# A change to a kernel

A Trainium2 kernel in Tile. Each change is traced through the code before it is run; then its result is given, and at the end why.

## The inputs

From the reference program:

~~~python
D_MODEL = 2048
BATCH = 1
SEQ = 256
DEPTH = 1
DEC_BATCH = 8
DEC_SEQ = 1
PAST_LEN = 2048
PAGE_SIZE = 128
HGRN_WIDTH = D_MODEL // 2
HGRN_HEAD_DIM = 128
HGRN_HEADS = HGRN_WIDTH // HGRN_HEAD_DIM
HGRN_CHUNK = 16
S5_WIDTH = D_MODEL - HGRN_WIDTH
S5_GROUP = 16
S5_GROUPS = S5_WIDTH // S5_GROUP
S5_STATE = 64
FFN_HIDDEN = -(-8 * D_MODEL // (3 * 256)) * 256
IN_PROJ_WIDTH = 4 * HGRN_WIDTH + S5_WIDTH + 2 * D_MODEL
RMS_EPS = 1e-6
kernel_name = 'hgrn2_s5_gated_hybrid_step'
_drawn_inputs = setup_inputs
def setup_inputs(seed: int = 0) -> dict:
    key = jax.random.key(seed)
    ks = jax.random.split(key, 26)
    nrm = jax.random.normal
    L, D, hw, sw = DEPTH, D_MODEL, HGRN_WIDTH, S5_WIDTH
    G, N, P = S5_GROUPS, S5_STATE, S5_GROUP
    inp = {}
    inp['x_prompt'] = nrm(ks[0], (BATCH, SEQ, D), jnp.float32)
    inp['x_sample'] = nrm(ks[1], (DEC_BATCH, DEC_SEQ, D), jnp.float32)
    inp['state_hgrn'] = 0.3 * nrm(ks[2], (L, DEC_BATCH, HGRN_HEADS, HGRN_HEAD_DIM, HGRN_HEAD_DIM), jnp.float32)
    inp['state_s5_re'] = 0.1 * nrm(ks[3], (L, DEC_BATCH, G, N), jnp.float32)
    inp['state_s5_im'] = 0.1 * nrm(ks[4], (L, DEC_BATCH, G, N), jnp.float32)
    inp['lb_logits'] = 0.1 * nrm(ks[5], (L + 1, hw), jnp.float32)
    inp['norm1_g'] = 1.0 + 0.02 * nrm(ks[6], (L, D), jnp.float32)
    inp['w_in'] = nrm(ks[7], (L, D, IN_PROJ_WIDTH), jnp.float32) * D ** -0.5
    inp['hgrn_norm_g'] = 1.0 + 0.02 * nrm(ks[8], (L, hw), jnp.float32)
    inp['s5_lam_re'] = -0.5 + 0.01 * nrm(ks[9], (L, G, N), jnp.float32)
    inp['s5_lam_im'] = (math.pi * jnp.arange(N, dtype=jnp.float32))[None, None, :] + 0.01 * nrm(ks[10], (L, G, N), jnp.float32)
    inp['s5_log_dt'] = jax.random.uniform(ks[11], (L, G), jnp.float32, math.log(1e-3), math.log(1e-1))
    inp['s5_B_re'] = nrm(ks[12], (L, G, N, P), jnp.float32) * (2 * P) ** -0.5
    inp['s5_B_im'] = nrm(ks[13], (L, G, N, P), jnp.float32) * (2 * P) ** -0.5
    inp['s5_C_re'] = nrm(ks[14], (L, G, P, N), jnp.float32) * N ** -0.5
    inp['s5_C_im'] = nrm(ks[15], (L, G, P, N), jnp.float32) * N ** -0.5
    inp['s5_D'] = nrm(ks[16], (L, sw), jnp.float32)
    inp['w_s5_glu'] = nrm(ks[17], (L, sw, 2 * sw), jnp.float32) * sw ** -0.5
    inp['w_proj_a'] = nrm(ks[18], (L, hw, D), jnp.float32) * hw ** -0.5
    inp['w_proj_b'] = nrm(ks[19], (L, sw, D), jnp.float32) * sw ** -0.5
    inp['w_out'] = nrm(ks[20], (L, D, D), jnp.float32) * D ** -0.5
    inp['norm2_g'] = 1.0 + 0.02 * nrm(ks[21], (L, D), jnp.float32)
    inp['w_ffn_up'] = nrm(ks[22], (L, D, 2 * FFN_HIDDEN), jnp.float32) * D ** -0.5
    inp['w_ffn_down'] = nrm(ks[23], (L, FFN_HIDDEN, D), jnp.float32) * FFN_HIDDEN ** -0.5
    inp['final_norm_g'] = 1.0 + 0.02 * nrm(ks[24], (D,), jnp.float32)
    return inp
def setup_inputs(seed=0):
    import zlib
    import numpy as np
    out = dict(_drawn_inputs(seed))
    spreads = {}
    factors = {'hgrn_norm_g': 8.0,
     's5_lam_re': 4.736,
     's5_C_re': 2.929,
     's5_C_im': 2.877,
     'norm2_g': 3.941,
     'final_norm_g': 2.819}
    for name, (base, spread) in spreads.items():
        noise = np.random.default_rng([zlib.crc32(name.encode()), seed]).standard_normal(out[name].shape)
        drawn = base * np.exp(spread * noise) if base else spread * noise
        out[name] = jnp.asarray(drawn.astype(out[name].dtype))
    for name, factor in factors.items():
        out[name] = (out[name] * factor).astype(out[name].dtype)
    return out
~~~

## The kernel

This version passes the check below. Parts that the changes do not touch are left out, as marked.

~~~python
import math
from contextlib import ExitStack
import concourse.bass as bass
import concourse.tile as tile
from concourse import mybir
from concourse._compat import with_exitstack
from concourse.masks import make_identity
F32 = mybir.dt.float32
F32R = mybir.dt.float32r
I32 = mybir.dt.int32
AF = mybir.ActivationFunctionType
ALU = mybir.AluOpType
MUL, ADD, SUB = ALU.mult, ALU.add, ALU.subtract
PSUM = bass.MemoryType.PSUM
DRAM = bass.MemoryType.DRAM
P = 128
D = 2048
NP = 256
NS = 8
NT = NP + NS
KD = D // P
HW = 1024
FF = 5632
NFF = FF // P
EPS = 1e-6
UK = 4
UN = 256
NRAW = 4
NSPL = 3
LATE = 130.0
# ... lines 31 to 37 stand in the diff
    t = ap.rearrange("p (n a) -> p a n", a=2) if len(ap.shape) == 2 else ap.rearrange("p j (n a) -> p j a n", a=2)
    return t
def lying(ap):
    return ap.rearrange("p (a n) -> p a n", a=2) if len(ap.shape) == 2 else ap.rearrange("p j (a n) -> p j a n", a=2)
def moving(ap):
    return ap.rearrange("p (a n) -> p n a", a=2)
def bc(ap, axis, n):
    shape = list(ap.shape)
    shape.insert(axis, n)
    return ap.unsqueeze(axis).broadcast_to(shape)
@with_exitstack
def hybrid_step(ctx: ExitStack, tc: tile.TileContext, x_prompt, x_sample, state_hgrn, state_s5_re,
                state_s5_im, lb_logits, norm1_g, w_in, hgrn_norm_g, s5_lam_re, s5_lam_im, s5_log_dt,
# ... lines 51 to 54 left out
    PE, V, S, G = nc.tensor, nc.vector, nc.scalar, nc.gpsimd
    ctx.enter_context(tc.manual_schedule())
    clk = {"pe": 0.0, "v": 0.0, "a": 0.0, "g": 0.0, "q": 0.0}
    st = {"dma": 0, "split": 0, "mm": 0, "slot": 0, "cur": None, "hurry": False, "table": None}
    wrote, read, rings, who = {}, {}, {}, {}
    def name_of(ap):
        t = ap.tensor
        n = t.name
        if n not in who:
            who[n] = None
            tag, meta = getattr(t, "tag", None), getattr(t, "tag_meta", None)
            bufs = getattr(meta, "bufs", None)
# ... lines 67 to 73 left out
    def run(e, ns, out, ins, late=0.0):
        t = clk[e]
        names = [name_of(a) for a in ins if isinstance(a, bass.AP)]
        o = name_of(out)
        for n in names:
            if not (e == "pe" and who[n] == "pe"):
                t = max(t, wrote.get(n, 0.0) + LATE)
        if who[o] != e:
            t = max(t, wrote.get(o, 0.0) + LATE)
        t = max(t, read.get(o, 0.0))
        t += ns
        clk[e] = t
        for n in names:
            read[n] = max(read.get(n, 0.0), t + late)
        wrote[o] = max(wrote.get(o, 0.0), t + late)
        who[o] = e
        if st["cur"]:
            st["cur"].done = max(st["cur"].done, t + late)
        return t
# ... lines 93 to 97 left out
    def tt(out, a, b, op):
        V.tensor_tensor(out, a, b, op=op)
        return run("v", 70 + 1.04 * size(out), out, (a, b))
    def stt(out, a, s, b, op0, op1):
        V.scalar_tensor_tensor(out, a, s, b, op0=op0, op1=op1)
        return run("v", 70 + 1.04 * size(out), out, (a, s, b))
    def ts(out, a, s1, s2=None, op0=MUL, op1=None):
        if op1 is None:
            V.tensor_scalar(out, a, s1, s2, op0=op0)
        else:
            V.tensor_scalar(out, a, s1, s2, op0=op0, op1=op1)
        return run("v", 70 + 0.6 * size(out), out, (a, s1, s2))
    def vcopy(out, a):
        V.tensor_copy(out, a)
        return run("v", 70 + 0.8 * size(out), out, (a,))
    def scan(out, a, b):
        V.tensor_tensor_scan(out, a, b, 0.0, op0=MUL, op1=ADD)
        return run("v", 70 + 1.04 * size(out), out, (a, b))
    def where(out, m, a):
        V.copy_predicated(out, m, a)
        return run("v", 70 + 1.04 * size(out), out, (out, m, a))
    def act(out, a, f=AF.Copy, **kw):
        S.activation(out, a, f, **kw)
        ns = 94 + 0.84 * size(out)
        if f not in (AF.Copy, AF.Square) and f != st["table"]:
            st["table"] = f
            ns += 1283
        return run("a", ns, out, (a, kw.get("scale"), kw.get("bias")))
    def mm(out, lhsT, rhs, start, stop):
        PE.matmul(out, lhsT, rhs, start=start, stop=stop)
        m = lhsT.shape[-1]
        run("pe", max(24, 0.7 * size(rhs)) if m <= 32 else max(214, 1.7 * size(rhs)), out, (lhsT, rhs))
    def tp(out, a, idn):
        PE.transpose(out, a, idn)
        run("pe", 109, out, (a, idn))
    def gdma(out, a):
        G.dma_start(out, a)
        run("g", 1000, out, (a,), 2500)
    const = ctx.enter_context(tc.tile_pool(name="const", bufs=1))
# ... lines 137 to 140 left out
    dram = ctx.enter_context(tc.tile_pool(name="dram", bufs=1, space=DRAM))
    accp = ctx.enter_context(tc.tile_pool(name="acc", bufs=2, space=PSUM))
    psp = ctx.enter_context(tc.tile_pool(name="ps", bufs=1, space=PSUM))
    free = {k: 0.0 for k in range(4)}
    class Bank:
# ... lines 146 to 149 left out
        def done(self):
            n = name_of(self.t)
            free[self.k] = max(read.get(n, 0.0), wrote.get(n, 0.0))
    def soon(t):
        return st["hurry"] or t <= clk["pe"] + SLACK
    def idle(n):
        return sum(soon(t) for t in free.values()) >= n
    def at_hand(*tiles):
        return all(soon(wrote.get(name_of(t), 0.0)) for t in tiles)
    def banks(n):
        return [Bank() for _ in range(n)]
# ... lines 161 to 171 left out
        for base in {"u": (4096,), "h": (1024, 3072, 2048, 0), "b": (7168,)}[what[0]]:
# ... lines 173 to 187 left out
    def load_to(n):
        while st["dma"] < min(n, len(wl)):
            i = st["dma"]
            k = wl[i].shape[1]
            t = wraw_p.tile([P, UK, UN], F32, tag="raw", name="raw")
            nc.sync.dma_start(t[:, :k], wl[i])
            run("q", 350 * k, t, (), 2000)
            raws[i] = (t, k)
            st["dma"] += 1
# ... lines 197 to 208 left out
        def __init__(self, gen, ahead=0.0):
# ... lines 210 to 226 left out
    def Task(gen, ahead=AHEAD):
        tasks.append(Side(gen, ahead))
    def push_evac(r):
        if hasattr(r, "send"):
            evacs.append(Side(r))
# ... lines 232 to 240 left out
    class X:
# ... lines 242 to 246 left out
        def split(self, a, b, src, scale=None, eng=None):
# ... lines 248 to 251 left out
        def upto(self, b, when):
            for c in range(self.ready, b):
                self.when[c] = when
            self.ready = b
# ... lines 256 to 276 left out
    def gemm(x, k, evac, half=None):
        acc = accp.tile([P, 2, 512], F32, tag="acc", name="acc")
        k0 = 0
        while k0 < k:
            i = st["mm"]
            load_to(i + NRAW + NSPL - 1)
            first = x.make is not None
            split_to(i + (2 if i and first else 1 if first else NSPL))
            advance_evacs()
            hi, lo, n = his.pop(i)
            x.made(k0 + n)
            split_to(i + (2 if first else 0))
            while x.ready < k0 + n:
                if not evac_step(True):
                    run_until(lambda: evacs or x.ready >= k0 + n)
            t = max([wrote[name_of(w)] for w in (hi, lo)] + [x.when[k0 + n - 1]]) + LATE
            if k0 == 0:
                t = max(t, read.get(name_of(acc), 0.0))
            clk["pe"] = max(clk["pe"], t)
            for j in range(2):
                o = acc[:, j, :NT]
                for q in range(n):
                    s = slice(P * j, P * j + P)
                    xhi, xlo = moving(x.hi[:, k0 + q]), moving(x.lo[:, k0 + q])
                    PE.matmul(o, hi[:, q, s], xhi, start=(k0 + q == 0), stop=False)
                    PE.matmul(o, hi[:, q, s], xlo, start=False, stop=False)
                    PE.matmul(o, lo[:, q, s], xhi, start=False, stop=(k0 + q == k - 1))
                clk["pe"] += 339 * n
                for w in (hi, lo):
                    read[name_of(w)] = clk["pe"]
                wrote[name_of(acc)] = clk["pe"]
                if first:
                    x.made(k0 + n + (j + 1) * (n if i == 0 else UK) // 2)
                else:
                    advance()
                if half and k0 + n == k:
                    half(acc[:, :, :NT], j)
            k0 += n
            st["mm"] += 1
        x.make = None
        if not half:
            st["ended"] = (evac, acc[:, :, :NT])
    def advance_evacs():
        if "ended" in st:
            evac, acc = st.pop("ended")
            push_evac(evac(acc))
# ... lines 323 to 325 left out
    def flat(t):
        return t.rearrange("p a c -> p (a c)")
    ident = const.tile([P, P], F32, name="ident")
    make_identity(nc, ident)
    ones = const.tile([P, P], F32, name="ones")
    V.memset(ones, 1.0)
    epst = const.tile([P, 1], F32, name="epst")
    V.memset(epst, EPS)
    warm = const.tile([P, 1], F32, name="warm")
    act(warm, epst, AF.Sqrt)
    gvec = const.tile([P, 80], F32, name="gvec")
# ... lines 337 to 342 stand in the diff
    def rsqrt_small(out, v, t):
        act(out, v, AF.Sqrt)
        V.reciprocal(out, out)
        tt(t, out, out, MUL)
# ... lines 347 to 438 stand in the diff
        pg, = banks(1)
        tp(pg.t[:, :64], gn, ident[:64, :64])
        yield 1
        vcopy(gvec[:, 16:80], pg.t[:, :64])
        pg.done()
        lt = const.tile([P, 4, 8], F32, name="lt")
        tt(lt[:, 0], gvec[:, 64:72], gvec[:, 72:80], ALU.max)
        tt(lt[:, 1], gvec[:, 64:72], lt[:, 0], SUB)
        tt(lt[:, 2], gvec[:, 72:80], lt[:, 0], SUB)
        act(lt[:, 1:3], lt[:, 1:3], AF.Exp)
        yield 2
        tt(lt[:, 3], lt[:, 1], lt[:, 2], ADD)
# ... lines 451 to 457 stand in the diff
    s5p = s5x.enter_context(tc.tile_pool(name="s5", bufs=1, side="right"))
    s5t = s5x.enter_context(tc.tile_pool(name="s5t", bufs=2, side="right"))
    V.memset(u_de[:, :, 0:3, 64:72], 0.0)
    u_st, u_done = {}, set()
    def small(shape, name):
        return s5p.tile(shape, F32, name=name)
    ext = [small([P, 4, 4, 2, 16], f"ext{k}") for k in range(2)]
    CA = [small([P, 4, 4, 2, 16], f"CA{k}") for k in range(2)]
    Kb = small([P, 3, P], "Kb")
    mk = small([P, 4, 64], "mk")
    E = [small([P, 4, 64], f"E{k}") for k in range(2)]
    H = [small([P, 4, 73], f"H{k}") for k in range(2)]
    gmask = small([P, 2], "gmask")
    for t in (*ext, *CA, Kb):
        G.memset(t, 0.0)
    V.memset(mk[:, :, 0], 0.0)
    for k in range(2):
        V.memset(H[k][:, :, 0], 0.0)
    rowg = small([P, 8], "rowg")
    G.memset(rowg, 0.0)
# ... lines 478 to 487 stand in the diff
                stack_u(p)
        return f
    def stack_u(p):
        v = s5t.tile([P, 2, 4, 72], F32, tag="ust", name="ust")
        for s in range(4):
            for n in range(2):
                gdma(v[32 * s:32 * s + 32, n], u_d[p][n, s].rearrange("(b q) c -> q b c", b=4))
        u_st[2 * p], u_st[2 * p + 1] = v[:, 0], v[:, 1]
    def own_exp(out, x, tmp):
# ... lines 497 to 499 left out
        ts(x, x, -88.0, 88.7, ALU.max, ALU.min)
        ts(t, x, 1.44269504088896341, magic, MUL, ADD)
        ts(n, t, magic, None, SUB)
        stt(r, n, -0.693359375, x, MUL, ADD)
        stt(r, n, 2.12194440e-4, r, MUL, ADD)
        ts(p, r, 1.9875691500e-4)
        yield 0
        for c in (1.3981999507e-3, 8.3334519073e-3, 4.1665795894e-2, 1.6666665459e-1, 5.0000001201e-1, 1.0):
            stt(p, p, c, r, ADD, MUL)
        yield 0
        ti = t.bitcast(I32)
        ts(ti, ti, 23, None, ALU.logical_shift_left)
        stt(out, p, 1.0, t, ADD, MUL)
    def sincos(s, c, th, tmp, itmp):
# ... lines 514 to 522 left out
        for k in (8.3321608736e-3, -1.6666654611e-1):
            stt(s, s, k, r2, ADD, MUL)
        stt(s, s, 1.0, r, ADD, MUL)
        yield 0
        ts(c, r2, 2.443315711809948e-5)
        for k in (-1.388731625493765e-3, 4.166664568298827e-2, -0.5):
            stt(c, c, k, r2, ADD, MUL)
        ts(c, c, 1.0, None, ADD)
        yield 0
        q = t.bitcast(I32)
        m, a, b = (itmp[:, k] for k in range(3))
        ts(m, q, 1, None, ALU.bitwise_and)
        vcopy(r, s)
        where(s, m, c)
        where(c, m, r)
        yield 0
        ts(a, q, 2, 30, ALU.bitwise_and, ALU.logical_shift_left)
        ts(b, q, 1, None, ALU.logical_shift_left)
        tt(b, b, q, ALU.bitwise_xor)
        ts(b, b, 2, 30, ALU.bitwise_and, ALU.logical_shift_left)
        tt(s.bitcast(I32), s.bitcast(I32), a, ALU.bitwise_xor)
        tt(c.bitcast(I32), c.bitcast(I32), b, ALU.bitwise_xor)
    def cmul(o_re, o_im, a_re, a_im, b_re, b_im, t1, t2):
        tt(t1, a_re, b_re, MUL)
        tt(t2, a_im, b_im, MUL)
        tt(o_re, t1, t2, SUB)
        tt(t1, a_re, b_im, MUL)
        tt(t2, a_im, b_re, MUL)
# ... lines 551 to 562 stand in the diff
        Cn = s5t.tile([P, 2, 64], F32, tag="Cn", name="Cn")
        for r, (b, c) in enumerate(((s5_B_re, s5_C_re), (s5_B_im, s5_C_im))):
            rows = b[0].rearrange("g n c -> (g n) c")[512 * nt:512 * nt + 512]
            gdma(Bs[:, r], rows.rearrange("(t p) c -> p t c", p=P))
            gdma(Cn[:, r], c[0].rearrange("g c n -> (g c) n")[P * nt:P * nt + P])
# ... lines 568 to 574 stand in the diff
        V.tensor_reduce(gmask[:, 0:1], rowg, axis=mybir.AxisListType.X, op=ADD)
        tp(pt.t[:, :96], pn, ident[:96, :96])
        for r in range(2):
            for a in range(2):
                tp(ph.t[:, r * 256 + a * 128:r * 256 + a * 128 + 128], h0n[:, r, a], ident)
        yield 2
        par = small([P, 3, 32], "par")
        vcopy(flat(par), pt.t[:, :96])
        lr, li, ld = (par[:, k] for k in range(3))
        h0 = small([P, 2, 8, 32], "h0")
        act(h0.rearrange("p r b t -> p (r b t)"), ph.t)
        pt.done()
        ph.done()
        tmp = small([P, 4, 32], "tmp")
        itmp = s5p.tile([P, 3, 32], I32, name="itmp")
        dt, mag, th, cs, sn = (small([P, 32], k) for k in ("dt", "mag", "th", "cs", "sn"))
# ... lines 591 to 598 left out
        Ap = [small([P, 32, 4], f"Ap{k}") for k in range(2)]
        V.memset(Ap[0][:, :, 0], 1.0)
        V.memset(Ap[1][:, :, 0], 0.0)
        t1, t2 = tmp[:, 0], tmp[:, 1]
# ... lines 603 to 668 left out
        cx = small([P, 2, 2, 64], "cx")
# ... lines 670 to 672 left out
        def four(k):
            return s5t.tile([P, 256], F32, tag=f"t{k}", name=f"t{k}")
        for nt in range(8):
# ... lines 676 to 790 left out
            xr, xi = four(1), four(3)
            scan(xr, flat(mk), flat(a1))
            scan(xi, flat(mk), flat(a3))
            xr, xi = (x.rearrange("p (t j) -> p t j", j=64) for x in (xr, xi))
            yield 0
            c1, c2 = (four(q).rearrange("p (t j) -> p t j", j=64) for q in (0, 2))
# ... lines 797 to 800 left out
            c1, c2 = (four(q).rearrange("p (t j) -> p t j", j=64) for q in (0, 2))
# ... lines 802 to 812 left out
            ud = u_de[:, nt]
            mm(yt[:, 0:216], Kb[:, 0], flat(ud[:, 0:3]), True, False)
            mm(yt[:, 72:216], Kb[:, 1], flat(ud[:, 0:2]), False, False)
            mm(yt[:, 144:216], Kb[:, 2], ud[:, 0], False, False)
            for s in range(4):
                for r in range(2):
                    for b in range(4):
                        j = s + 1 if s < 3 else 0
                        rhs = H[r][:, b, 0:72] if s < 3 else H[r][:, b, 1:73]
                        mm(yt[32 * b:32 * b + 32, 72 * s:72 * s + 72], CA[r][:, b, j].rearrange("p g c -> p (g c)"),
# ... lines 823 to 826 left out
            stt(flat(ud), flat(ud), s5d[:, nt:nt + 1], yt[:, 0:288], MUL, ADD)
            yb.done()
        u_done.add("y")
        yield 3
        while not idle(2):
            yield 1
        po, po2 = banks(2)
        for r in range(2):
            tp(po.t[0:32, r * P:r * P + P], hp[:, r], ident)
        for r in range(2):
            for a in range(2):
# ... lines 838 to 846 stand in the diff
        for r, (a, b) in enumerate(((re_prompt, re_sample), (im_prompt, im_sample))):
            gdma(a[0, 0].rearrange("(t g) n -> t (g n)", g=2), fo[:, r])
# ... lines 849 to 854 stand in the diff
    hp1 = hgx.enter_context(tc.tile_pool(name="hg1", bufs=1))
    hp2 = hgx.enter_context(tc.tile_pool(name="hg2", bufs=2))
# ... lines 857 to 870 stand in the diff
    V.memset(qz, 0.0)
    sel = hp1.tile([P, NS], F32, name="sel")
    tt(sel, ident[:, 0:NS], ident[:, 32:32 + NS], ADD)
    tt(sel, sel, ident[:, 64:64 + NS], ADD)
    tt(sel, sel, ident[:, 96:96 + NS], ADD)
    V.memset(q2[:, :, 0:4], 0.0)
    V.memset(k2[:, :, 4:8], 0.0)
    fa = hp1.tile([P, 4, 32], F32, name="fa")
    fr = hp1.tile([P, 4, 32], F32, name="fr")
    V.memset(fa, 0.0)
    V.memset(fr, 0.0)
    for lv, (k, r, a0, a1) in enumerate(((2, 1, 0, 0), (4, 2, 3, 4), (8, 4, 5, 8), (8, 0, 1, 8))):
        V.memset(fr[:, lv].rearrange("p (c k) -> p c k", k=k)[:, :, r], 1.0)
        if a1 > a0:
            V.memset(fa[:, lv].rearrange("p (c k) -> p c k", k=k)[:, :, a0:a1], 1.0)
    hd = [dict() for _ in range(4)]
    def og_evac(p):
        def f(acc):
            if p > 1:
                run_until(lambda: hd[p - 2].get("back", 0) == 2)
# ... lines 891 to 899 stand in the diff
    def f_evac(p):
        def g(acc):
            if p:
                run_until(lambda: "fk" in hd[p - 1])
# ... lines 904 to 910 stand in the diff
                    ts(f[:, j], sg[:, j], omlb[:, n:n + 1], lbt[:, n:n + 1], MUL, ADD)
                hd[p]["f"] = f
            return steps()
        return g
    def q_evac(p):
        def g(acc):
# ... lines 917 to 926 stand in the diff
        def g(acc):
# ... lines 928 to 934 stand in the diff
        d = hd[p]
        while "f" not in d or (p and "s1" not in hd[p - 1]):
            yield 1
        yield 1
        f = d["f"]
        sm = hp2.tile([P, 3, 2, NS], F32, tag="sm", name="sm")
        d["sm"] = sm
        k = hp1.tile([P, 2, NP], F32, tag="k", name="k")
        act(k, f[:, :, 0:NP], AF.Copy, scale=-1.0, bias=1.0)
        g = hp1.tile([P, 2, NP], F32, tag="g", name="g")
        act(g, f[:, :, 0:NP], AF.Ln)
        vcopy(sm[:, 0], f[:, :, NP:NT])
        ts(sm[:, 1], f[:, :, NP:NT], -1.0, 1.0, MUL, ADD)
        d["fk"] = True
        yield 1
        b = hp1.tile([P, 2, NP], F32, tag="b", name="b")
        scan(flat(b), smask, flat(g))
        e1, e2 = (hp1.tile([P, 2, NP], F32, tag=f"e{q}", name=f"e{q}") for q in range(1, 3))
        e3, e4 = g, b
        ch = lambda t: flat(t).rearrange("p (c t) -> p c t", t=16)
# ... lines 955 to 960 left out
        act(e3, g, AF.Exp, scale=-1.0)
# ... lines 962 to 1008 left out
        sc = hp1.tile([P, 4, P], F32, tag="sc", name="sc")
        while not idle(3):
            yield 1
        pkn, *pas = banks(3)
        for j in range(2):
            plv, pdg = pas[j].t[:, 0:2 * P], pas[j].t[:, 2 * P:4 * P]
            for m in range(2):
                c0 = t0 = m * P
                b = 2 * j + m
                tp(pkn.t[:, b * P:b * P + P], k3[:, b], ident)
                mm(pdg[:, c0:c0 + P], kd[:, j, t0:t0 + P], qd[:, j, t0:t0 + P], True, True)
                mm(plv[:, c0:c0 + P], k2f[:, b], q2f[:, b], True, False)
                for a in range(2):
                    mm(plv[64 * a:64 * a + 32, c0 + 64 * a + 32:c0 + 64 * a + 64], k1[:, 2 * b + a], q1[:, 2 * b + a],
                       False, False)
                for a in range(4):
                    s = t0 + 32 * a
                    mm(plv[32 * a:32 * a + 16, c0 + 32 * a + 16:c0 + 32 * a + 32], ku[:, j, s:s + 16],
                       qin[:, j, s + 16:s + 32], False, True)
                yield 1
        yield 1
        for j in range(2):
# ... lines 1031 to 1037 stand in the diff
        act(flat(knat), pkn.t)
        pkn.done()
        while "i" not in d:
            yield 1
        yield 2
        it = d["i"]
        while not idle(2):
            yield 1
        pin, pis = banks(2)
        for j in range(2):
            tp(pis.t[0:NS, j * P:j * P + P], it[:, j, NP:NT], ident)
        for j in range(2):
            for m in range(2):
                c0 = (2 * j + m) * P
                tp(pin.t[:, c0:c0 + P], it[:, j, m * P:m * P + P], ident)
        d["ix"] = True
        yield 2
        isn = hp1.tile([NS, 2 * P], F32, tag="isn", name="isn")
        act(isn, pis.t[0:NS, 0:2 * P])
        gdma(is_d[p], isn)
        d["is"] = True
        inat = hp1.tile([P, 4, P], F32, tag="inat", name="inat")
        act(flat(inat), pin.t)
        pin.done()
        pis.done()
# ... lines 1063 to 1080 left out
    def sample_task(p):
# ... lines 1082 to 1091 left out
        sm = d["sm"]
# ... lines 1093 to 1112 left out
    def back_task(p, j):
# ... lines 1114 to 1124 left out
        po, pm = banks(2)
        inat, sc, s1 = d["inat"], d["sc"], d["s1"]
        rows = pm.t[:, 2 * P + NS:3 * P + NS]
        for i in range(2):
            for b in range(4):
                m = 4 * i + b
                mm(rows[32 * b:32 * b + 32], qz[:, m], d[f"smp{j}"][:, m], i == 0, i == 1)
        o = po.t[:, 0:NT]
        mm(o[:, 0:P], inat[:, 2 * j], sc[:, 2 * j], True, True)
        mm(o[:, P:NP], inat[:, 2 * j + 1], sc[:, 2 * j + 1], True, False)
        mm(o[:, P:NP], s1[:, j], d["q3"][:, j], False, True)
        ro = hp1.tile([P, P], F32, tag="ro", name="ro")
        act(ro, rows)
        yield 1
        mm(o[:, NP:NT], ro, sel, True, True)
        yield 2
        o2 = hp1.tile([P, NT], F32, tag="o2", name="o2")
        act(o2, o, AF.Square)
        yield 2
        mm(pm.t[:, 0:NT], ones, o2, True, True)
        yield 2
        act(o2, pm.t[:, 0:NT], AF.Ln, scale=1.0 / P, bias=epst)
        act(o2, o2, AF.Exp, scale=-0.5)
        yield 1
        t = oaf[:, n]
        stt(t, o, hng[:, n:n + 1], o2, MUL, MUL)
        po.done()
        pm.done()
        tt(t, t, d["og"][:, j], MUL)
        d["back"] = d.get("back", 0) + 1
# ... lines 1155 to 1161 stand in the diff
        Task(front_task(p))
        for j in range(2):
            Task(back_task(p, j))
        Task(sample_task(p))
    tasks.append(tasks.pop(0))
    for what in TURN[1:]:
        for evac in {"u": (u_evac,), "h": (f_evac, og_evac, i_evac, q_evac), "b": (gb_evac,)}[what[0]]:
            gemm(h, KD, evac(int(what[1])))
# ... lines 1170 to 1172 left out
    mgx = ctx.enter_context(ExitStack())
    mg = mgx.enter_context(tc.tile_pool(name="mg", bufs=1))
    mg2 = mgx.enter_context(tc.tile_pool(name="mg2", bufs=2))
    part = mg.tile([P, KD, NT], F32, name="part")
    oa = X(mg.tile([P, 8, NT], F32R, name="oa_hi"), mg.tile([P, 8, NT], F32R, name="oa_lo"))
    def oa_evac():
        for n in range(0, 8, 2):
            yield from oa.split(n, n + 2, oaf[:, n:n + 2])
# ... lines 1181 to 1192 stand in the diff
        gemm(oa, 8, pa_evac(p, sga.pop(p)))
    gate_a(0)
    z = X(mg.tile([P, 8, NT], F32R, name="z_hi"), mg.tile([P, 8, NT], F32R, name="z_lo"))
    def z_task():
        while "y" not in u_done:
            yield 1
        for n in range(8):
            zt = mg2.tile([P, NT], F32, tag="zt", name="zt")
            act(zt[:, 0:NP].rearrange("p (c s) -> p s c", s=4), u_de[:, n, :, 0:64], AF.Gelu)
            act(zt[:, NP:NT], u_de[:, n, 3, 64:72], AF.Gelu)
# ... lines 1203 to 1205 left out
            z.upto(n + 1, tt(lo, halves(zt), hi.bitcast(F32), SUB))
            yield 0
    Task(z_task())
    for p in range(PA):
        pa_pair(p)
    run_until(lambda: "s5" in u_done)
    s5x.close()
    xtp = ctx.enter_context(tc.tile_pool(name="x2", bufs=1, side="right"))
# ... lines 1214 to 1246 stand in the diff
            tt(t, acc, sg, MUL)
            yield 1
            yield from ob.split(2 * p, 2 * p + 2, t)
        return f
    for p in range(4):
        sg = mg2.tile([P, 2, NT], F32, tag="sga", name="sga")
        gemm(z, 8, sig_evac(sg))
        gemm(z, 8, glu_evac(p, sg))
    for p in range(PA, 8):
        pa_pair(p)
    mgd = X(xa.tile([P, KD, NT], F32R, tag="xh", name="m_hi"), xa.tile([P, KD, NT], F32R, tag="xl", name="m_lo"))
    def pb_evac(p, sg):
        def f(acc):
            tt(sg, acc, sg, MUL)
            yield 1
            tt(sg, sg, part[:, 2 * p:2 * p + 2], ADD)
            yield 1
            yield from mgd.split(2 * p, 2 * p + 2, sg)
        return f
    for p in range(8):
        sg = mg2.tile([P, 2, NT], F32, tag="sga", name="sga")
        gdma(sg, sgb_d[p])
        gemm(ob, 8, pb_evac(p, sg))
# ... lines 1270 to 1275 left out
    fp2 = ctx.enter_context(tc.tile_pool(name="ffn2", bufs=2))
# ... lines 1277 to 1280 left out
    def sumsq(p):
        sq = fp2.tile([P, 2, NT], F32, tag="sq", name="sq")
# ... lines 1283 to 1287 left out
        def f(acc):
            q = slice(2 * p, 2 * p + 2)
            tt(x2[:, q], acc, x2[:, q], ADD)
            yield 1
            for n in (2 * p, 2 * p + 1):
                act(lying(x2g.hi[:, n]), halves(x2[:, n]), scale=g2[:, n:n + 1])
            yield 1
            for n in (2 * p, 2 * p + 1):
                stt(lying(x2g.lo[:, n]), halves(x2[:, n]), g2[:, n:n + 1], lying(x2g.hi[:, n]).bitcast(F32), MUL, SUB)
            x2g.upto(2 * p + 2, clk["v"])
            yield from sumsq(p)
# ... lines 1299 to 1316 left out
        def f(acc):
            t = fp2.tile([P, 2, NT], F32, tag="ft", name="ft")
            tt(t, acc, bc(rst, 1, 2), MUL)
            yield 1
            act(sl, t, AF.Silu)
        return f
    def up_evac(x, p, sl):
        def f(acc):
            t = fp2.tile([P, 2, NT], F32, tag="ft", name="ft")
            tt(t, acc, bc(rst, 1, 2), MUL)
            tt(t, t, sl, MUL)
            yield 1
            yield from x.split(2 * p, 2 * p + 2, t)
# ... lines 1330 to 1335 left out
    def last_evac(p):
        def f(acc):
            tt(x2[:, 2 * p:2 * p + 2], acc, x2[:, 2 * p:2 * p + 2], ADD)
            if p == 0:
                act(warm, epst, AF.Sqrt)
            yield 1
            yield from sumsq(p)
            xg = fp2.tile([P, 2, NT], F32, tag="sl", name="xg")
            for j in range(2):
                act(xg[:, j], x2[:, 2 * p + j], scale=gf[:, 2 * p + j:2 * p + j + 1])
            yield 2
            py, pys = banks(2)
            for j in range(2):
                turn(p, j, xg, py, pys)
            yield 2
            back(p, slice(0, 2), py, pys)
            py.done()
            pys.done()
        return f
    def turn(p, j, xg, py, pys):
        for m in range(2):
            tp(py.t[:, (2 * m + j) * P:(2 * m + j + 1) * P], xg[:, j, m * P:m * P + P], ident)
        tp(pys.t[0:NS, j * P:j * P + P], xg[:, j, NP:NT], ident)
    def back(p, js, py, pys):
        c0, c1 = UN * p + P * js.start, UN * p + P * js.stop
        act(ynp[:, :, c0:c1], py.t.rearrange("p (m x) -> p m x", m=2)[:, :, P * js.start:P * js.stop])
        vcopy(yns[:, c0:c1], pys.t[0:NS, P * js.start:P * js.stop])
    fr_ = fp.tile([P, 3, 4], F32, name="fr_")
    def last_half(acc, j):
        n = 14 + j
        if j == 0:
            flush()
            V.memset(fr_, 1.0)
            fin["xg"] = fp2.tile([P, 2, NT], F32, tag="sl", name="xg")
            fin["sq"] = fp2.tile([P, 2, NT], F32, tag="sq", name="sq")
            fin["b"] = banks(4)
        xg, sq, (pr, py, pys, py2) = fin["xg"], fin["sq"], fin["b"]
        tt(x2[:, n], acc[:, j], x2[:, n], ADD)
        act(sq[:, j], x2[:, n], AF.Square)
        act(xg[:, j], x2[:, n], scale=gf[:, n:n + 1])
        if j == 0:
# ... lines 1377 to 1383 stand in the diff
        turn(7, 0, xg, py, pys)
        back(7, slice(0, 1), py, pys)
        sums(sq[:, 1], False, True)
        ts(fr_[:, 0, 0:2], pr.t[:, 0:2], 1.0 / D, EPS, MUL, ADD)
        ts(fr_[0:NS, 0, 2:3], pr.t[0:NS, 2:3], 1.0 / D, EPS, MUL, ADD)
        rsqrt_small(fr_[:, 1], fr_[:, 0], fr_[:, 2])
        turn(7, 1, xg, py2, pys)
        back(7, slice(1, 2), py2, pys)
    for hf in range(2):
        fx = X(*ff)
        for p in range(11):
            sl = fp2.tile([P, 2, NT], F32, tag="sl", name="sl")
            gemm(x2g, KD, g_evac(sl))
            gemm(x2g, KD, up_evac(fx, p, sl))
        for p in range(8):
            gemm(fx, 22, last_evac(p) if hf else down_evac(p), last_half if hf and p == 7 else None)
    for q in range(4):
        s = slice(512 * q, 512 * q + 512)
        act(ynp[:, 0, s], ynp[:, 0, s], scale=fr_[:, 1, 0:1])
        ts(ynp[:, 1, s], ynp[:, 1, s], fr_[:, 1, 1:2])
        for m in range(2):
            nc.sync.dma_start(y_prompt[0, m * P:m * P + P, s], ynp[:, m, s])
    ts(yns, yns, fr_[0:NS, 1, 2:3])
    nc.sync.dma_start(y_sample[:, 0], yns)
_INS = ['x_prompt', 'x_sample', 'state_hgrn', 'state_s5_re', 'state_s5_im', 'lb_logits', 'norm1_g', 'w_in',
        'hgrn_norm_g', 's5_lam_re', 's5_lam_im', 's5_log_dt', 's5_B_re', 's5_B_im', 's5_C_re', 's5_C_im', 's5_D',
# ... lines 1410 to 1413 left out
def kernel(**inputs):
# ... lines 1415 to 1421 left out
    for name in _INS:
        a = _np.ascontiguousarray(inputs[name])
        arrays[f"in_{name}_dram"] = a
        args.append(nc.dram_tensor(f"in_{name}_dram", a.shape, _mybir.dt.from_np(a.dtype), kind="ExternalInput").ap())
    for i, (shape, dtype) in enumerate(_OUTS):
        dt = _mybir.dt.from_np(_np.dtype(dtype))
        args.append(nc.dram_tensor(f"out_{i}_dram", shape, dt, kind="ExternalOutput").ap())
# ... lines 1429 to 1432 left out
~~~

## The check

Each version is built for the chip and then run in the instruction-level simulator with its race detector on. The run must end, and the outputs must be finite and agree with the reference within bounds. A version can fail by a data race, a semaphore race, a deadlock, NaN or inf, wrong values, a read of memory that it has not written, or a refusal by the build. The simulator fills memory that was never written with NaN and refuses most reads of bytes that still belong to an earlier tile. Tile gives a tile its slot at its first write; tiles of one tag take their slots in the order in which the code first writes them, while other ready work may be reordered; a deadlock over slots is found when the kernel is built.

## Change 1, to the kernel above

~~~diff
--- before.py
+++ after.py
@@ -31,7 +31,7 @@
 SLACK = 0.0
 AHEAD = 2500.0
 AHEAD_S5 = 2500.0
-WARM = 36
+WARM = 10
 PA = 7
 TURN = "u0 u1 h0 u2 u3 h1 b0 h2 b1 h3 b2 b3 b4 b5 b6 b7".split()
 def halves(ap):
@@ -337,6 +337,7 @@
     lbt = const.tile([P, 8], F32, name="lbt")
     omlb = const.tile([P, 8], F32, name="omlb")
     sgb_d = dram.tile([8, P, 2, NT], F32, name="sgb_d")
+    x2_d = dram.tile([4, P, 4, NT], F32, name="x2_d")
     is_d = dram.tile([4, NS, 2 * P], F32, name="is_d")
     u_d = [dram.tile([2, 4, P, 72], F32, name=f"u_d{p}") for p in range(4)]
     h = X(xa.tile([P, KD, NT], F32R, tag="xh", name="h_hi"), xa.tile([P, KD, NT], F32R, tag="xl", name="h_lo"))
@@ -347,92 +348,87 @@
         tt(t, t, v, MUL)
         ts(t, t, -0.5, 1.5, MUL, ADD)
         tt(out, out, t, MUL)
-    blocks = [(0, P, x_prompt[0, 0:P]), (P, P, x_prompt[0, P:NP]), (NP, NS, x_sample[:, 0])]
+    rows = [(0, P), (P, P), (NP, NS)]
     mix = ctx.enter_context(ExitStack())
     mixp = mix.enter_context(tc.tile_pool(name="mix", bufs=1))
     u_de = mixp.tile([P, 8, 4, 72], F32, name="u_de")
     oaf = mixp.tile([P, 8, NT], F32, name="oaf")
     startx = ctx.enter_context(ExitStack())
     sp = startx.enter_context(tc.tile_pool(name="start", bufs=1))
-    xb = []
-    for o, n, src in blocks:
-        xb.append(sp.tile([n, D], F32, name=f"x{o}"))
-    nc.scalar.dma_start(xb[2], blocks[2][2])
-    for b in range(2):
-        for q in range(2):
-            nc.sync.dma_start(xb[b][:, q * 1024:(q + 1) * 1024], blocks[b][2][:, q * 1024:(q + 1) * 1024])
+    xp = sp.tile([P, 2, D], F32, name="xp")
+    xs = sp.tile([NS, D], F32, name="xs")
     gn1 = sp.tile([16, P], F32, name="gn1")
+    x2s = sp.tile([P, KD, NT], F32, name="x2s")
+    xrow = (xp[:, 0], xp[:, 1], xs)
+    clk["q"] = 1500.0
     nc.scalar.dma_start(gn1, norm1_g[0].rearrange("(c p) -> c p", p=P))
+    for c0, c1 in ((0, 512), (512, D)):
+        nc.scalar.dma_start(xs[:, c0:c1], x_sample[:, 0, c0:c1])
+    c0 = 0
+    for i, c1 in enumerate((256, 512, 1024, 1536, 2048)):
+        nc.sync.dma_start(xp[:, :, c0:c1], x_prompt[0].rearrange("(b p) d -> p b d", p=P)[:, :, c0:c1])
+        clk["q"] += 4.0 * (c1 - c0)
+        load_to(min(i + 1, 4))
+        c0 = c1
     gn = const.tile([64, P], F32, name="gn")
     r0 = 0
     for a, n in ((norm2_g[0], 16), (final_norm_g, 16), (hgrn_norm_g[0], 8), (s5_D[0], 8)):
         G.dma_start(gn[r0:r0 + n], a.rearrange("(c p) -> c p", p=P))
         r0 += n
     G.dma_start(gn[48:64], lb_logits.rearrange("a (c p) -> (a c) p", p=P))
-    clk["q"] = 10500.0
-    load_to(4)
     pw_, pg = banks(2)
-    def warm_up(n):
-        for _ in range(n):
-            mm(pw_.t[:, 0:P], ones, ones, True, True)
-    warm_up(WARM - 8)
+    for _ in range(WARM):
+        mm(pw_.t[:, 0:P], ones, ones, True, True)
     tp(pg.t[:, :16], gn1, ident[:16, :16])
-    warm_up(8)
+    vcopy(gvec[:, 0:16], pg.t[:, :16])
     pw_.done()
-    ss = sp.tile([P, 2, 3], F32, name="ss")
+    pg.done()
+    ss = const.tile([P, 2, 3], F32, name="ss")
+    rs = const.tile([P, 3], F32, name="rs")
+    rt = const.tile([P, 3], F32, name="rt")
+    rsb = const.tile([P, NT], F32, name="rsb")
     V.memset(ss, 0.5)
-    sq = sp.tile([P, 1024], F32, name="sq")
-    sq2 = sp.tile([P, 1024], F32, name="sq2")
-    def ssq_a(b, c0, c1, out):
-        n = blocks[b][1]
-        act(sq[:n, 0:c1 - c0], xb[b][:, c0:c1], AF.Square, accum_out=out[:n])
-    def ssq_v(b, c0, c1, out):
-        n = blocks[b][1]
-        V.scalar_tensor_tensor(sq2[:n, 0:c1 - c0], xb[b][:, c0:c1], 1.0, xb[b][:, c0:c1], op0=MUL, op1=MUL,
-                               accum_out=out[:n])
-    ssl = sp.tile([P, 1], F32, name="ssl")
-    rs = sp.tile([P, 3], F32, name="rs")
-    rt = sp.tile([P, 3], F32, name="rt")
-    def rows(b, a, c0, c1):
-        ts(xb[b][:, c0:c1], xb[b][:, c0:c1], rs[:blocks[b][1], a:a + 1])
-    ssq_a(2, 0, 1024, ss[:, 0, 1:2])
-    ssq_v(2, 1024, 2048, ss[:, 1, 1:2])
-    ssq_a(0, 0, 1024, ss[:, 0, 0:1])
-    ssq_v(0, 1024, 2048, ss[:, 1, 0:1])
-    tt(ss[:, 0, 0:2], ss[:, 0, 0:2], ss[:, 1, 0:2], ADD)
-    ts(ss[:, 0, 0:2], ss[:, 0, 0:2], 1.0 / D, EPS, MUL, ADD)
-    rsqrt_small(rs[:, 0:2], ss[:, 0, 0:2], rt[:, 0:2])
-    ssq_a(1, 0, 1024, ss[:, 0, 2:3])
-    rows(0, 0, 0, 512)
-    rows(2, 1, 0, 512)
-    ssq_v(1, 1024, 1536, ss[:, 1, 2:3])
-    ssq_a(1, 1536, 2048, ssl)
-    for c in range(512, 1536, 512):
-        act(xb[0][:, c:c + 512], xb[0][:, c:c + 512], scale=rs[:, 0:1])
-    stt(ss[:, 0, 2:3], ss[:, 0, 2:3], ssl, ss[:, 1, 2:3], ADD, ADD)
-    ts(ss[:, 0, 2:3], ss[:, 0, 2:3], 1.0 / D, EPS, MUL, ADD)
-    rsqrt_small(rs[:, 2:3], ss[:, 0, 2:3], rt[:, 2:3])
-    rows(1, 2, 0, 512)
-    vcopy(gvec[:, 0:16], pg.t[:, :16])
-    pg.done()
-    rows(2, 1, 512, 2048)
-    act(xb[0][:, 1536:], xb[0][:, 1536:], scale=rs[:, 0:1])
+    def sumsq1():
+        sq = sp.tile([P, 1024], F32, name="sq")
+        sq2 = sp.tile([P, 1024], F32, name="sq2")
+        for b, (_, n) in enumerate(rows):
+            act(sq[:n], xrow[b][:, 0:1024], AF.Square, accum_out=ss[:n, 0, b:b + 1])
+            V.scalar_tensor_tensor(sq2[:n], xrow[b][:, 1024:D], 1.0, xrow[b][:, 1024:D], op0=MUL, op1=MUL,
+                                   accum_out=ss[:n, 1, b:b + 1])
+            run("v", 1250, sq2, ())
+    def norm1_evac():
+        yield 1
+        tt(ss[:, 0], ss[:, 0], ss[:, 1], ADD)
+        ts(ss[:, 0], ss[:, 0], 1.0 / D, EPS, MUL, ADD)
+        rsqrt_small(rs, ss[:, 0], rt)
+        dg = s5t.tile([P, 256], F32, tag="t0", name="dg")
+        dg2 = s5t.tile([P, 256], F32, tag="t1", name="dg2")
+        for b in range(2):
+            ts(dg[:, P * b:P * b + P], ident, rs[:, b:b + 1])
+        ts(dg2[:, 0:NS], ident[:, 0:NS], rs[:, 2:3])
+        yield 1
+        pb, = banks(1)
+        mm(pb.t[:, 0:NP], ones, dg, True, True)
+        mm(pb.t[:, NP:NT], ones, dg2[:, 0:NS], True, True)
+        yield 1
+        vcopy(rsb, pb.t[:, :NT])
+        pb.done()
     def h_evac():
         for c in range(KD):
             px, = banks(1)
-            cc = slice(c * P, c * P + P)
-            for b, (o, n, _) in enumerate(blocks):
-                tp(px.t[:, o:o + n], xb[b][:, cc], ident[:n, :n])
+            for b, (o, n) in enumerate(rows):
+                tp(px.t[:, o:o + n], xrow[b][:, c * P:c * P + P], ident[:n, :n])
             hi, lo, src = lying(h.hi[:, c]), lying(h.lo[:, c]), halves(px.t[:, :NT])
             act(hi, src, scale=gvec[:, c:c + 1])
             stt(lo, src, gvec[:, c:c + 1], hi.bitcast(F32), MUL, SUB)
+            h.upto(c + 1, clk["v"])
+            (act if c % 2 else vcopy)(x2s[:, c], px.t[:, :NT])
             px.done()
-            h.upto(c + 1, clk["v"])
-            if c % 4 == 1 and c < 12:
-                rows(1, 2, 128 * c + 384, 128 * c + 896)
+            if c % 4 == 3:
+                gdma(x2_d[c // 4], x2s[:, c - 3:c + 1])
             yield
     for e in ("pe", "v", "a"):
-        clk[e] = 13000.0
+        clk[e] = 4500.0
     h.make = h_evac()
     def lb_evac():
         yield 1
@@ -451,7 +447,6 @@
         V.reciprocal(lt[:, 3], lt[:, 3])
         tt(lbt, lt[:, 1], lt[:, 3], MUL)
         ts(omlb, lbt, -1.0, 1.0, MUL, ADD)
-    push_evac(lb_evac())
     g2, gf = gvec[:, 16:32], gvec[:, 32:48]
     hng, s5d = gvec[:, 48:56], gvec[:, 56:64]
     s5x = ctx.enter_context(ExitStack())
@@ -478,10 +473,12 @@
     G.affine_select(out=rowg, in_=rowg, compare_op=ALU.is_ge, fill=1.0, base=0, pattern=[[-16, 8]], channel_multiplier=1)
     def u_evac(p):
         def f(acc):
+            yield 0
             for j in range(2):
                 n = 2 * p + j
-                act(u_de[:, n, :, 0:64], acc[:, j, 0:NP].rearrange("p (c s) -> p s c", s=4))
-                act(u_de[:, n, 3, 64:72], acc[:, j, NP:NT])
+                four_ = lambda t: t.rearrange("p (c s) -> p s c", s=4)
+                tt(u_de[:, n, :, 0:64], four_(acc[:, j, 0:NP]), four_(rsb[:, 0:NP]), MUL)
+                tt(u_de[:, n, 3, 64:72], acc[:, j, NP:NT], rsb[:, NP:NT], MUL)
             gdma(u_d[p].rearrange("n s q c -> q n s c"), u_de[:, 2 * p:2 * p + 2])
             u_done.add(p)
             if p < 2:
@@ -551,12 +548,12 @@
         tt(o_im, t1, t2, ADD)
     pn = small([96, P], "pn")
     ld2 = small([96, 2], "ld2")
-    nc.scalar.dma_start(pn[0:32], s5_lam_re[0].rearrange("(t g) n -> t (g n)", g=2))
-    nc.scalar.dma_start(pn[32:64], s5_lam_im[0].rearrange("(t g) n -> t (g n)", g=2))
-    nc.scalar.dma_start(ld2[64:96], s5_log_dt[0].rearrange("(t g) -> t g", g=2))
+    gdma(pn[0:32], s5_lam_re[0].rearrange("(t g) n -> t (g n)", g=2))
+    gdma(pn[32:64], s5_lam_im[0].rearrange("(t g) n -> t (g n)", g=2))
+    gdma(ld2[64:96], s5_log_dt[0].rearrange("(t g) -> t g", g=2))
     h0n = small([P, 2, 2, P], "h0n")
     for r, a in enumerate((state_s5_re, state_s5_im)):
-        nc.scalar.dma_start(h0n[:, r], a[0].rearrange("b (t g) n -> (b t) (g n)", g=2).rearrange("(a p) x -> p a x", p=P))
+        gdma(h0n[:, r], a[0].rearrange("b (t g) n -> (b t) (g n)", g=2).rearrange("(a p) x -> p a x", p=P))
     BC = {}
     def load_bc(nt):
         Bs = s5t.tile([P, 2, 4, 16], F32, tag="Bs", name="Bs")
@@ -568,7 +565,7 @@
         BC[nt] = (Bs, Cn)
     def s5_task():
         load_bc(0)
-        while not idle(2):
+        while not (idle(2) and at_hand(pn, ld2, h0n)):
             yield 1
         pt, ph = banks(2)
         vcopy(pn[64:96].rearrange("t (g n) -> t g n", g=2), bc(ld2[64:96], 2, 64))
@@ -838,9 +835,9 @@
                 tp(po2.t[:, (2 * r + a) * P:(2 * r + a + 1) * P],
                    hs[:, r, 4 * a:4 * a + 4].rearrange("p b t -> p (b t)"), ident)
         yield 2
-        fo = small([32, 2, P], "fo")
+        fo = cx[0:32].rearrange("p r g n -> p r (g n)")
         fo2 = h0n
-        act(flat(fo), po.t[0:32, 0:256])
+        act(fo, po.t[0:32, 0:256].rearrange("p (r x) -> p r x", r=2))
         act(fo2.rearrange("p r a x -> p (r a x)"), po2.t)
         po.done()
         po2.done()
@@ -849,6 +846,9 @@
             gdma(b[0].rearrange("b (t g) n -> (b t) (g n)", g=2).rearrange("(a p) x -> p a x", p=P), fo2[:, r])
         u_done.add("s5")
     gemm(h, KD, u_evac(0))
+    sumsq1()
+    push_evac(norm1_evac())
+    push_evac(lb_evac())
     Task(s5_task(), AHEAD_S5)
     startx.close()
     hgx = ctx.enter_context(ExitStack())
@@ -857,14 +857,13 @@
     smask = hp1.tile([P, 512], F32, name="smask")
     V.memset(smask, 1.0)
     V.memset(smask.rearrange("p (c t) -> p c t", t=16)[:, :, 0], 0.0)
-    cmask = hp1.tile([P, 2, P], F32, name="cmask")
+    cmask = hp1.tile([P, P], F32, name="cmask")
     G.memset(cmask, 1.0)
-    G.affine_select(out=cmask, in_=cmask, compare_op=ALU.is_ge, fill=0.0, base=0, pattern=[[0, 2], [1, P]],
+    G.affine_select(out=cmask, in_=cmask, compare_op=ALU.is_ge, fill=0.0, base=0, pattern=[[1, P]],
                     channel_multiplier=-1)
-    for a in range(2):
-        cj = cmask[:, a].rearrange("p (j t) -> p j t", t=16)
-        G.affine_select(out=cj, in_=cj, compare_op=ALU.is_ge, fill=0.0, base=0, pattern=[[-16, 8], [0, 16]],
-                        channel_multiplier=1)
+    cj = cmask.rearrange("p (j t) -> p j t", t=16)
+    G.affine_select(out=cj, in_=cj, compare_op=ALU.is_ge, fill=0.0, base=0, pattern=[[-16, 8], [0, 16]],
+                    channel_multiplier=1)
     q2 = hp1.tile([P, 4, 8, 16], F32, name="q2")
     k2 = hp1.tile([P, 4, 8, 16], F32, name="k2")
     qz = hp1.tile([P, NS, 32], F32, name="qz")
@@ -891,9 +890,11 @@
             def steps():
                 sg = hp1.tile([P, 2, NT], F32, tag="sg", name="sg")
                 og = hp2.tile([P, 2, NT], F32, tag="ogs", name="ogs")
-                act(sg, acc, AF.Sigmoid)
+                tt(og, acc, bc(rsb, 1, 2), MUL)
                 yield 1
-                tt(og, acc, sg, MUL)
+                act(sg, og, AF.Sigmoid)
+                yield 1
+                tt(og, og, sg, MUL)
                 hd[p]["og"] = og
             return steps()
         return f
@@ -904,7 +905,9 @@
             def steps():
                 sg = hp1.tile([P, 2, NT], F32, tag="sg", name="sg")
                 f = hp1.tile([P, 2, NT], F32, tag="f", name="f")
-                act(sg, acc, AF.Sigmoid)
+                tt(sg, acc, bc(rsb, 1, 2), MUL)
+                yield 1
+                act(sg, sg, AF.Sigmoid)
                 yield 1
                 for j in range(2):
                     n = 2 * p + j
@@ -917,10 +920,12 @@
             d = hd[p]
             run_until(lambda: "e" in d)
             e1, e2 = d["e"]
-            qp = acc[:, :, 0:NP]
+            qt = hp1.tile([P, 2, NT], F32, tag="sg", name="sg")
+            qp = qt[:, :, 0:NP]
+            tt(qt, acc, bc(rsb, 1, 2), MUL)
             tt(e1, qp, e1, MUL)
             tt(e2, qp, e2, MUL)
-            vcopy(d["sm"][:, 2], acc[:, :, NP:NT])
+            vcopy(d["sm"][:, 2], qt[:, :, NP:NT])
             d["q"] = True
         return g
     def i_evac(p):
@@ -928,7 +933,7 @@
             if p:
                 run_until(lambda: "ix" in hd[p - 1])
             t = hp1.tile([P, 2, NT], F32, tag="i", name="i")
-            act(t, acc)
+            tt(t, acc, bc(rsb, 1, 2), MUL)
             hd[p]["i"] = t
         return g
     def front_task(p):
@@ -1031,7 +1036,8 @@
             sv = flat(sc[:, 2 * j:2 * j + 2])
             act(sv, pas[j].t[:, 0:2 * P])
             yield 1
-            where(sv, flat(cmask).bitcast(I32), pas[j].t[:, 2 * P:4 * P])
+            where(sc[:, 2 * j:2 * j + 2], bc(cmask.bitcast(I32), 1, 2),
+                  pas[j].t[:, 2 * P:4 * P].rearrange("p (m t) -> p m t", m=2))
             pas[j].done()
         d["sc"] = sc
         knat = hp1.tile([P, 4, P], F32, tag="knat", name="knat")
@@ -1155,7 +1161,9 @@
     def gb_evac(p):
         def f(acc):
             sg = hp2.tile([P, 2, NT], F32, tag="sgb", name="sgb")
-            act(sg, acc, AF.Sigmoid)
+            tt(sg, acc, bc(rsb, 1, 2), MUL)
+            yield 1
+            act(sg, sg, AF.Sigmoid)
             gdma(sgb_d[p], sg)
         return f
     for p in range(4):
@@ -1181,12 +1189,18 @@
     push_evac(oa_evac())
     def sig_evac(sg):
         return lambda acc: act(sg, acc, AF.Sigmoid)
+    def gate_evac(sg):
+        def f(acc):
+            tt(sg, acc, bc(rsb, 1, 2), MUL)
+            yield 1
+            act(sg, sg, AF.Sigmoid)
+        return f
     def pa_evac(p, sg):
         return lambda acc: tt(part[:, 2 * p:2 * p + 2], acc, sg, MUL)
     sga = {}
     def gate_a(p):
         sga[p] = mg2.tile([P, 2, NT], F32, tag="sga", name="sga")
-        gemm(h, KD, sig_evac(sga[p]))
+        gemm(h, KD, gate_evac(sga[p]))
     def pa_pair(p):
         if p < 7:
             gate_a(p + 1)
@@ -1214,33 +1228,9 @@
     x2 = xtp.tile([P, KD, NT], F32, name="x2")
     obx = ctx.enter_context(ExitStack())
     obp = obx.enter_context(tc.tile_pool(name="ob", bufs=1, side="right"))
-    xrp = obx.enter_context(tc.tile_pool(name="xr", bufs=2, side="right"))
     ob = X(obp.tile([P, 8, NT], F32R, name="ob_hi"), obp.tile([P, 8, NT], F32R, name="ob_lo"))
-    def x_task():
-        def load(q):
-            xr = xrp.tile([P, 3, UN], F32, tag="xr", name="xr")
-            for b, (o, n, src) in enumerate(blocks):
-                gdma(xr[:n, b], src[:, q * UN:(q + 1) * UN])
-            return xr
-        ahead = [load(0)]
-        for q in range(8):
-            if q < 7:
-                ahead.append(load(q + 1))
-            yield 2
-            xr = ahead.pop(0)
-            while not at_hand(xr):
-                yield 1
-            for j in range(2):
-                c = 2 * q + j
-                while not idle(1):
-                    yield 1
-                px, = banks(1)
-                for b, (o, n, _) in enumerate(blocks):
-                    tp(px.t[:, o:o + n], xr[:n, b, j * P:j * P + P], ident[:n, :n])
-                yield 1
-                act(x2[:, c], px.t[:, :NT])
-                px.done()
-    Task(x_task())
+    for q in range(4):
+        gdma(x2[:, 4 * q:4 * q + 4], x2_d[q])
     def glu_evac(p, sg):
         def f(acc):
             t = mg2.tile([P, 2, NT], F32, tag="zo", name="zo")
@@ -1377,7 +1367,7 @@
             return
         def sums(t, start, stop):
             for b in (2, 0, 1):
-                o, m, _ = blocks[b]
+                o, m = rows[b]
                 mm(pr.t[0:m, b:b + 1], t[:, o:o + m], ones[:, 0:1], start and b == 2, stop and b == 1)
         sums(sqa, True, False)
         sums(sq[:, 0], False, False)
~~~

### Trace

1. The hunks in order.
- `WARM` goes from 36 to 10.
- A DRAM tile `x2_d` [4, P, 4, NT] is added.
- The start block is rewritten. `xp`, `xs`, `x2s` are in pool `start`; `ss`, `rs`, `rt`, `rsb` are in `const`; input loads are interleaved with `load_to`; `sumsq1` and `norm1_evac` are new; `h_evac` transposes unscaled rows and also writes `x2s` and `x2_d`.
- `lb_evac` is pushed after the first gemm.
- `u_evac` becomes a generator that multiplies by `rsb`.
- Loads of `pn`, `ld2`, `h0n` move to the GpSimd queue, and `s5_task` waits on `at_hand`.
- `fo` becomes a view of `cx`.
- `cmask` shrinks to [P, P] and is broadcast in `where`.
- The `og`, `f`, `q`, `i`, `gb` evacuations and the gate multiply by `rsb`; `q` takes a tile of tag `sg`.
- `x_task` is replaced by four reads of `x2_d`; `sums` unpacks `rows`.

2. Algebra. Before, each token row was scaled by its rsqrt and each feature by `gvec`. Now `hi`/`lo` hold x times `gvec`, and the token factor commutes with the contraction over features. Does every product of `h` get the factor? `TURN` names u, h and b: `u_evac`, `f_evac`, `og_evac`, `i_evac`, `q_evac`, `gb_evac` each multiply by `rsb`. The last user is `gate_a`, now with `gate_evac`. `sig_evac` remains only for `z`, which needs no factor. The set is complete.

3. Is `rsb` correct? `sumsq1` writes `ss[:n, 0, b]` for columns 0:1024 and `ss[:n, 1, b]` for 1024:2048. For b=2 only rows 0..7 are written; `V.memset(ss, 0.5)` fills the rest, so `rs` is finite throughout. `dg[:, 128b:128b+128]` is `ident` times `rs[:, b]`; `ones` as stationary sums over partitions, so column t receives token t's factor on all 128 partitions. `dg2[:, 0:8]` has diagonal rows 0..7 and zeros below, which gives 8 sample tokens at 256:264. Only the eight written columns of `dg2` are read.

4. Two matmuls with start share bank `pb`. The PSUM page of the Trainium skill says a starting matmul clears bits over the bank, not data. Columns 0:256 and 256:264 are disjoint and neither accumulates later, so both results survive until `vcopy(rsb, pb.t[:, :NT])`.

5. Order of `rsb` before its readers. `gemm(h, KD, u_evac(0))` leaves its evacuation in `st["ended"]`. Then `sumsq1()` issues, and `norm1_evac` and `lb_evac` are pushed. `u_evac(0)` is pushed by the next gemm's `advance_evacs`, and its leading `yield 0` keeps its body out of the push. `evacs.append` puts it behind `norm1_evac`; `evac_step` is left out, but an append queue taken from the front gives the right order.
`i_evac(0)` runs at its push, as gemm number 5 begins, four gemms later.

6. Can this chain deadlock? `norm1_evac` puts matmuls on TensorE, and `u_evac(0)` must read the accumulator before gemm 2 reuses that slot (`bufs=2`). If the `ones`/`dg` matmuls were issued behind gemm 2's first matmul, TensorE would wait on itself. Time available: gemm 1 lasts 16 x 2 x 339 = 10.8 us in the model. `sumsq1` costs three of 1250 on VectorE and about 954 each on ScalarE; the Newton chain adds a table load of 1283 and under 1.5 us of small operations. Issue near 7 to 8 us fits, though VectorE also does weight splits. `advance` is called in each of gemm 1's eight half chunks. The exact stepping is left out, so this stays a moderate risk, not a finding.

7. Start block buffers. The five pieces of `x_prompt`, 256, 512, 1024, 1536, 2048, cover all columns. `load_to(min(i + 1, 4))` ends at 4, equal to `NRAW`. `xs` is written by two halves covering D. `xrow[b]` for b=0,1 is a [P, D] view; `tp` with `ident[:n, :n]` and n=8 for the third is shaped correctly. `gvec[:, 0:16]` is copied before `h_evac` is stepped.
Space: `start` now has 16384 + 8192 + 512 + 16896 + 4096 + 4096 = 50176 bytes, about 16 KiB more, but it closes before `hg1` and `hg2`, whose printed tiles are of that order. `const` grows about 1.1 KiB while `cmask` saves 512 and `fo` 1024. The full total is not visible.

8. `h_evac` trips. c=0: three transposes, `act` hi, `stt` lo, `vcopy` x2s. c=3: `act` copy, then `gdma(x2_d[0], x2s[:, 0:4])`. c=15: `gdma(x2_d[3], x2s[:, 12:16])` precedes the `yield`, so it is issued within gemm 0 and before `startx.close()`. The two engines' reads of one PSUM bank are serialized by Tile's bank tracking. The later `gdma(x2[:, 4q:4q+4], x2_d[q])` depends on these writes through the tile; the values are raw x transposed, as `x_task` produced.

9. Tag `sg`, one slot. The order per pair is f, og, q. Could `qt`, written at push, land between og's `act(sg, og)` and `tt(og, og, sg)`? Og is pushed as gemm i begins, q's evacuation only after gemm q: two gemms, over 20 us, for two short steps. The suspicion closes on time, not on a wait. `qt` itself has all its reads in the same call, and `e1`, `e2` come after `run_until`.

10. Tags `t0`, `t1` in `s5t` have two slots; `dg` and `dg2` take one each and are released by the matmuls. `s5_task` reaches `four` far later. The same [P, 256] shape is used.

11. The gate. `pa_evac(p)` runs at push and reads `sga[p]`. For p < 7, gate p+1's gemm lies between gate p and that push, and for every p pa's own gemm does too, so `act(sg, sg, AF.Sigmoid)` of gate p has been issued. The slot for `sga[p + 2]` is first written after `pa_evac(p)`.
`gb_evac(7)` as a generator uses `hp2`; lines 1170 to 1172 that drain before the pools close are left out, so nothing is claimed there.

12. Small operands. `cmask` with one pattern [1, P] keeps t >= p, and `cj` keeps the 16-blocks, as before. `bc(cmask.bitcast(I32), 1, 2)` gives [P, 2, P], matching `sc[:, 2j:2j+2]` and the PSUM view. `tt(..., acc, bc(rsb, 1, 2))` has one PSUM input, which the PSUM page allows, and `rst` is used in the same shape. `u_evac` operands are [P, 4, 64] on all three.
`fo` is [32, 2, 128] from `cx[0:32]`; its final reuse is ordered by Tile. `at_hand` has times, because `gdma` records `wrote` for `pn`, `ld2`, `h0n`. `ld2[64:96]` is written before the `vcopy` into `pn[64:96]`.

13. Removed names. `blocks` and `xb` have no printed reader left; `rows` as a list serves `h_evac`, `sumsq1` and `sums`, while `back_task` and `load_bc` bind their own local `rows`.

14. Weighing. No fault is certain. The riskiest new access is `u_evac(0)` reading `rsb`, closed by `push_evac(norm1_evac())` standing before the next gemm's `advance_evacs`; the residual risk is a build deadlock if the `dg` matmuls come late on TensorE. The forecast is a pass.

Verdict before the run: it passes the check (chance of passing: 74 in 100).

### Result

The version passed the check. It also gave the right result on a Trainium2 chip.

## Why change 1 passed

A near version read memory that it had not written, or went out of bounds:

~~~text
RuntimeError: Attempt to read data for sbuf tensor rsb_154 (id: 29) accessed memory that's uninitialized
~~~

From that version to this one:

~~~diff
--- before.py
+++ after.py
@@ -474,4 +474,5 @@
     def u_evac(p):
         def f(acc):
+            yield 0
             for j in range(2):
                 n = 2 * p + j
~~~

The likeliest break was the first read of `rsb`. `gemm(h, KD, u_evac(0))` only stores `st["ended"] = (evac, acc[:, :, :NT])`. `sumsq1()` follows and `push_evac(norm1_evac())` queues the generator whose last steps write `rsb`. The next gemm reaches `advance_evacs`, which runs `push_evac(evac(acc))`.

With `yield 0` in its body, `f` is a generator function. `evac(acc)` executes nothing, the result has `send`, and `evacs.append(Side(r))` places it behind `norm1_evac`. `vcopy(rsb, pb.t[:, :NT])` is then emitted before `tt(u_de[:, n, :, 0:64], ...)`.

Without that line `f` is a plain function. `evac(acc)` emits the multiplies inside the argument of `push_evac`, while `norm1_evac`, which must pass three yields before the `vcopy`, has not got there. The read then has no earlier writer for Tile to order it after. The message names exactly this tile: `sbuf tensor rsb_154` "uninitialized". Which read met it is not named; likely the prompt half of `u_evac(0)`.

The deciding rule, that a call to a generator function runs no body, comes from the code's Python. The NaN-or-refusal rule for unwritten bytes is the check's.

The trace in hindsight. Step 5 decided it: "its leading `yield 0` keeps its body out of the push", and the queue order does the rest. It rested on the left-out `evac_step`.

Step 14 is false in "closed by `push_evac(norm1_evac())` standing before the next gemm's `advance_evacs`": the near version has that push in the same place and failed; the `yield 0` closes it.

Step 6 is false on the printed lines in "a table load of 1283": `act(warm, epst, AF.Sqrt)` had already set `st["table"]`, and Copy and Square do not change it. Its 10.8 us (16 x 2 x 339 = 10,848 ns) holds.

The pass settles step 6's slot deadlock, the space left open in step 7, and the left-out drain in step 11. Step 9 rested on timing.

To carry over. When an evacuation callback starts to read a tile that a queued generator writes, check whether the callback is itself a generator: a plain function runs at the push, ahead of everything still in the queue.
